# Vector-engine order of the last third's Strassen operand preparation (tiles 5, 6, 7), ahead of the up projection

A Trainium2 kernel in raw Bass, reviewed for correctness before it was run.

## The reference

~~~python
import math
import jax, jax.numpy as jnp
from jax import lax
import numpy as np
D_MODEL = 1024
BATCH = 1
SEQ = 1024
DEPTH = 2
DEC_BATCH = 8
DEC_SEQ = 8
PAST_LEN = 4096
PAGE_SIZE = 128
HEAD_DIM = 64
GMLP_HEADS = 8
GMLP_WIDTH = GMLP_HEADS * HEAD_DIM
CHUNK = 128
ATTN_HEADS = 8
KV_HEADS = 2
GQA_GROUP = ATTN_HEADS // KV_HEADS
ATTN_WIDTH = ATTN_HEADS * HEAD_DIM
KV_WIDTH = KV_HEADS * HEAD_DIM
WINDOW = 128
ROPE_THETA = 10000.0
MIX_WIDTH = GMLP_WIDTH + ATTN_WIDTH
IN_WIDTH = 2 * GMLP_WIDTH + ATTN_WIDTH + 2 * KV_WIDTH
D_FF = 2816
CONV_WIDTH = 3
LN_EPS = 1e-5
DEEPNORM_ALPHA = (2.0 * DEPTH) ** 0.25
DEEPNORM_BETA = (8.0 * DEPTH) ** -0.25
NEG_INF = -1e30
kernel_name = "hybrid_gmlp_swa_sink_convffn_deepnorm_step"
def layer_norm(x, g, b):
    xf = x.astype(jnp.float32)
    mu = jnp.mean(xf, axis=-1, keepdims=True)
    var = jnp.mean(jnp.square(xf - mu), axis=-1, keepdims=True)
    y = (xf - mu) * lax.rsqrt(var + LN_EPS)
    return (y * g.astype(jnp.float32) + b.astype(jnp.float32)).astype(x.dtype)
def rotary(x, pos):
    half = HEAD_DIM // 2
    inv_freq = ROPE_THETA ** (-jnp.arange(half, dtype=jnp.float32) / half)
    ang = pos.astype(jnp.float32)[:, None] * inv_freq[None, :]
    cos = jnp.cos(ang)[:, None, :]
    sin = jnp.sin(ang)[:, None, :]
    xf = x.astype(jnp.float32)
    x1, x2 = xf[..., :half], xf[..., half:]
    out = jnp.concatenate([x1 * cos - x2 * sin, x2 * cos + x1 * sin], axis=-1)
    return out.astype(x.dtype)
def chunk_spatial(v, w_s, b_s):
    L = v.shape[-3]
    wm = jnp.where(jnp.tril(jnp.ones((L, L), dtype=bool)), w_s, 0.0)
    return jnp.einsum('hts,...shc->...thc', wm.astype(v.dtype), v) + b_s.T[:, :, None].astype(v.dtype)
def sink_attention(q, k, v, q_pos, k_pos, sinks):
    scale = HEAD_DIM ** -0.5
    s = jnp.einsum('...qhgd,...shd->...hgqs', q, k).astype(jnp.float32) * scale
    diff = q_pos[..., :, None] - k_pos[..., None, :]
    mask = (diff >= 0) & (diff < WINDOW) & (k_pos[..., None, :] >= 0)
    s = jnp.where(mask[..., None, None, :, :], s, NEG_INF)
    sink = sinks.astype(jnp.float32).reshape(KV_HEADS, GQA_GROUP)[:, :, None, None]
    m = jnp.maximum(jnp.max(s, axis=-1, keepdims=True), sink)
    p = jnp.exp(s - m)
    denom = jnp.sum(p, axis=-1, keepdims=True) + jnp.exp(sink - m)
    p = (p / denom).astype(v.dtype)
    return jnp.einsum('...hgqs,...shd->...qhgd', p, v).astype(q.dtype)
def trunk_layer(x, pos, is_prompt, swa_k_prev, swa_v_prev, conv_prev,
                w_in, gmlp_ln_g, gmlp_ln_b, w_spatial, b_spatial, attn_sinks, w_out,
                ln1_g, ln1_b, w_up, conv_w, conv_b, w_down, ln2_g, ln2_b):
    Bn, T, _ = x.shape
    h = jnp.einsum('btd,de->bte', x, w_in)
    o1 = GMLP_WIDTH
    o2 = o1 + GMLP_WIDTH
    o3 = o2 + ATTN_WIDTH
    o4 = o3 + KV_WIDTH
    z_u = jax.nn.gelu(h[..., :o1], approximate=False).reshape(Bn, T, GMLP_HEADS, HEAD_DIM)
    z_v = jax.nn.gelu(h[..., o1:o2], approximate=False).reshape(Bn, T, GMLP_HEADS, HEAD_DIM)
    z_v = layer_norm(z_v, gmlp_ln_g, gmlp_ln_b)
    q = rotary(h[..., o2:o3].reshape(Bn, T, ATTN_HEADS, HEAD_DIM), pos)
    k = rotary(h[..., o3:o4].reshape(Bn, T, KV_HEADS, HEAD_DIM), pos)
    v = h[..., o4:].reshape(Bn, T, KV_HEADS, HEAD_DIM)
    if is_prompt:
        nc = T // CHUNK
        f = chunk_spatial(z_v.reshape(Bn, nc, CHUNK, GMLP_HEADS, HEAD_DIM), w_spatial, b_spatial)
        f = f.reshape(Bn, T, GMLP_HEADS, HEAD_DIM)
        nb = T // WINDOW
        qb = q.reshape(Bn, nb, WINDOW, KV_HEADS, GQA_GROUP, HEAD_DIM)
        k_cur = k.reshape(Bn, nb, WINDOW, KV_HEADS, HEAD_DIM)
        v_cur = v.reshape(Bn, nb, WINDOW, KV_HEADS, HEAD_DIM)
        k_prev = jnp.concatenate([jnp.zeros_like(k_cur[:, :1]), k_cur[:, :-1]], axis=1)
        v_prev = jnp.concatenate([jnp.zeros_like(v_cur[:, :1]), v_cur[:, :-1]], axis=1)
        k_band = jnp.concatenate([k_prev, k_cur], axis=2)
        v_band = jnp.concatenate([v_prev, v_cur], axis=2)
        start = jnp.arange(nb, dtype=jnp.int32) * WINDOW
        q_pos = start[:, None] + jnp.arange(WINDOW, dtype=jnp.int32)[None, :]
        k_pos = start[:, None] + jnp.arange(-WINDOW, WINDOW, dtype=jnp.int32)[None, :]
        attn = sink_attention(qb, k_band, v_band, q_pos, k_pos, attn_sinks)
        attn = attn.reshape(Bn, T, ATTN_HEADS, HEAD_DIM)
        new_k = k[:, -WINDOW:]
        new_v = v[:, -WINDOW:]
        conv_prefix = jnp.zeros((Bn, CONV_WIDTH - 1, 2 * D_FF), x.dtype)
    else:
        f = chunk_spatial(z_v, w_spatial[:, :T, :T], b_spatial[:, :T])
        qs = q.reshape(Bn, T, KV_HEADS, GQA_GROUP, HEAD_DIM)
        k_all = jnp.concatenate([swa_k_prev, k], axis=1)
        v_all = jnp.concatenate([swa_v_prev, v], axis=1)
        k_pos = jnp.concatenate([pos[0] - WINDOW + jnp.arange(WINDOW, dtype=jnp.int32), pos])
        attn = sink_attention(qs, k_all, v_all, pos, k_pos, attn_sinks)
        attn = attn.reshape(Bn, T, ATTN_HEADS, HEAD_DIM)
        new_k = k_all[:, -WINDOW:]
        new_v = v_all[:, -WINDOW:]
        conv_prefix = conv_prev
    gmlp_out = (z_u * f).reshape(Bn, T, GMLP_WIDTH)
    mix = jnp.concatenate([gmlp_out, attn.reshape(Bn, T, ATTN_WIDTH)], axis=-1)
    mix = jnp.einsum('bte,ed->btd', mix, w_out)
    x = layer_norm(DEEPNORM_ALPHA * x + mix, ln1_g, ln1_b)
    up = jnp.einsum('btd,df->btf', x, w_up)
    hp = jnp.concatenate([conv_prefix, up], axis=1)
    hc = conv_b + sum(conv_w[i] * hp[:, i:i + T] for i in range(CONV_WIDTH))
    new_conv = hp[:, -(CONV_WIDTH - 1):]
    g, u = hc[..., :D_FF], hc[..., D_FF:]
    y = jnp.einsum('btf,fd->btd', jax.nn.gelu(g, approximate=False) * u, w_down)
    x = layer_norm(DEEPNORM_ALPHA * x + y, ln2_g, ln2_b)
    return x, new_k, new_v, new_conv, z_v
def setup_inputs(seed: int = 0) -> dict:
    key = jax.random.key(seed)
    ks = jax.random.split(key, 24)
    def nrm(k, shape, scale):
        return jax.random.normal(k, shape, jnp.float32) * scale
    return {
        "x_prompt": nrm(ks[0], (BATCH, SEQ, D_MODEL), 1.0),
        "x_sample": nrm(ks[1], (DEC_BATCH, DEC_SEQ, D_MODEL), 1.0),
        "cache_swa_k": nrm(ks[2], (DEPTH, DEC_BATCH, WINDOW, KV_HEADS, HEAD_DIM), 1.0),
        "cache_swa_v": nrm(ks[3], (DEPTH, DEC_BATCH, WINDOW, KV_HEADS, HEAD_DIM), 1.0),
        "cache_conv": nrm(ks[4], (DEPTH, DEC_BATCH, CONV_WIDTH - 1, 2 * D_FF), 1.0),
        "w_in": nrm(ks[5], (DEPTH, D_MODEL, IN_WIDTH), D_MODEL ** -0.5),
        "gmlp_ln_g": 1.0 + nrm(ks[6], (DEPTH, GMLP_HEADS, HEAD_DIM), 0.02),
        "gmlp_ln_b": nrm(ks[7], (DEPTH, GMLP_HEADS, HEAD_DIM), 0.02),
        "w_spatial": nrm(ks[8], (DEPTH, GMLP_HEADS, CHUNK, CHUNK), 0.5 * CHUNK ** -0.5),
        "b_spatial": 1.0 + nrm(ks[9], (DEPTH, GMLP_HEADS, CHUNK), 0.02),
        "attn_sinks": nrm(ks[10], (DEPTH, ATTN_HEADS), 0.5),
        "w_out": nrm(ks[11], (DEPTH, MIX_WIDTH, D_MODEL), MIX_WIDTH ** -0.5 * DEEPNORM_BETA),
        "ln1_g": 1.0 + nrm(ks[12], (DEPTH, D_MODEL), 0.02),
        "ln1_b": nrm(ks[13], (DEPTH, D_MODEL), 0.02),
        "w_up": nrm(ks[14], (DEPTH, D_MODEL, 2 * D_FF), D_MODEL ** -0.5),
        "conv_w": nrm(ks[15], (DEPTH, CONV_WIDTH, 2 * D_FF), CONV_WIDTH ** -0.5),
        "conv_b": nrm(ks[16], (DEPTH, 2 * D_FF), 0.02),
        "w_down": nrm(ks[17], (DEPTH, D_FF, D_MODEL), D_FF ** -0.5 * DEEPNORM_BETA),
        "ln2_g": 1.0 + nrm(ks[18], (DEPTH, D_MODEL), 0.02),
        "ln2_b": nrm(ks[19], (DEPTH, D_MODEL), 0.02),
    }
def reference(x_prompt, x_sample, cache_swa_k, cache_swa_v, cache_conv,
              w_in, gmlp_ln_g, gmlp_ln_b, w_spatial, b_spatial, attn_sinks, w_out,
              ln1_g, ln1_b, w_up, conv_w, conv_b, w_down, ln2_g, ln2_b):
    pos_prompt = jnp.arange(x_prompt.shape[1], dtype=jnp.int32)
    pos_sample = PAST_LEN + jnp.arange(x_sample.shape[1], dtype=jnp.int32)
    xp, xs = x_prompt, x_sample
    kp_list, vp_list, cp_list = [], [], []
    ks_list, vs_list, cs_list, gs_list = [], [], [], []
    for l in range(DEPTH):
        weights = (w_in[l], gmlp_ln_g[l], gmlp_ln_b[l], w_spatial[l], b_spatial[l], attn_sinks[l],
                   w_out[l], ln1_g[l], ln1_b[l], w_up[l], conv_w[l], conv_b[l], w_down[l],
                   ln2_g[l], ln2_b[l])
        xp, kp, vp, cp, _ = trunk_layer(xp, pos_prompt, True, None, None, None, *weights)
        xs, kn, vn, cn, gv = trunk_layer(xs, pos_sample, False, cache_swa_k[l], cache_swa_v[l],
                                         cache_conv[l], *weights)
        kp_list.append(kp)
        vp_list.append(vp)
        cp_list.append(cp)
        ks_list.append(kn)
        vs_list.append(vn)
        cs_list.append(cn)
        gs_list.append(gv)
    new_swa_k_prompt = jnp.stack(kp_list, axis=0)
    new_swa_v_prompt = jnp.stack(vp_list, axis=0)
    new_conv_prompt = jnp.stack(cp_list, axis=0)
    new_swa_k_sample = jnp.stack(ks_list, axis=0)
    new_swa_v_sample = jnp.stack(vs_list, axis=0)
    new_conv_sample = jnp.stack(cs_list, axis=0)
    new_gmlp_v_sample = jnp.stack(gs_list, axis=0)
    return (xp, xs, new_swa_k_prompt, new_swa_v_prompt, new_conv_prompt,
            new_swa_k_sample, new_swa_v_sample, new_conv_sample, new_gmlp_v_sample)
_drawn_inputs = setup_inputs
def setup_inputs(seed=0):
    import zlib
    import numpy as np
    out = dict(_drawn_inputs(seed))
    spreads = {}
    factors = {'gmlp_ln_g': 2.733,
     'gmlp_ln_b': 2.867,
     'b_spatial': 8.0,
     'attn_sinks': 8.0,
     'conv_b': 6.132}
    for name, (base, spread) in spreads.items():
        noise = np.random.default_rng([zlib.crc32(name.encode()), seed]).standard_normal(out[name].shape)
        drawn = base * np.exp(spread * noise) if base else spread * noise
        out[name] = __import__('jax').numpy.asarray(drawn.astype(out[name].dtype))
    for name, factor in factors.items():
        out[name] = (out[name] * factor).astype(out[name].dtype)
    return out
~~~

## The kernel before

This version passed the check below.

Parts that the change does not touch are left out, as marked.

~~~python
from contextlib import ExitStack
import numpy as np
import concourse.bass as bass
from concourse import mybir
F32 = mybir.dt.float32
F32R = mybir.dt.float32r
ACT = mybir.ActivationFunctionType
ALU = mybir.AluOpType
AX = mybir.AxisListType
P = 128
D, SEQ, DEPTH, DB, DS = 1024, 1024, 2, 8, 8
HD, HEADS, KV, WINDOW, PAST = 64, 8, 2, 128, 4096
DFF = 2816
NS = DB * DS
T = SEQ + NS
KD = D // P
HK = KD // 2
NB = SEQ // P
HT = SEQ // 2
HS = NS // 2
HW_ = HT + HS
CH = [(0, 384), (384, 768), (768, T)]
INT = 14
NZ = 10
FT = DFF // P
UPT = 2 * FT
ORDER = [0, 1, 2, 3, 4, 5, 10, 11, 12, 13, 6, 7, 8, 9]
T_ZV, T_K, T_V, T_ZU, T_Q = 0, 4, 5, 6, 10
MIX = 6
EPS = 1e-5
ALPHA = (2.0 * DEPTH) ** 0.25
SCALE = HD ** -0.5
NEG = -1e30
XS = 4
GM_V = 10
NTOK = NB + 1
ZC = [2, 1, 1, 2, 1, 1, 1, 1]
ZAT = [2 + sum(ZC[:b]) for b in range(NB + 1)]
C3 = [(0, 1, 2), (3, 4, 8), (5, 6, 7)]
CORD = [t for g in C3 for t in g]
G3 = [(0, 1, 2), (3, 4, 5), (6, 7, 8)]
KORD = [4, 5, 6, 7, 0, 1, 2, 3]
OUTU = len(G3) * KD
WIO = INT + OUTU
DNU = len(G3) * FT
C0 = HS - 2
SA = HS + SEQ
UW = SA + DB * (2 + DS)
CV = UW - 2 - C0
UWX = UW + 8
B_11, B_12, B_S2, B_S1, B_S3, B_22, B_S4 = range(7)
SPLIT = [B_11, B_12, B_S2, B_S1, B_22, B_S3, B_S4]
SUMS = [B_S1, B_S2, B_S4, B_S3]
# ... lines 54 to 80 left out
def parts(t):
    return 1 if t < HK else 3
def xo_n(l, t, part):
    last = C3[2]
    n = sum(parts(u) for u in CORD[:6])
    if t in last:
        n += 3 * part + last.index(t)
    else:
        n = sum(parts(u) for u in CORD[:CORD.index(t)]) + part
    return l * sum(parts(u) for u in CORD) + n + 1
def ts_n(l, t, i):
    last = C3[2]
    n = sum(0 if u < HK else 4 if u < NB else 8 for u in CORD[:CORD.index(t)]) + i
    if t in last:
# ... lines 95 to 100 left out
M_OPS = [(4, 8, 0, 3), (0, 4, 0, 3), (0, 8, 3, 4), (0, 8, 4, 5), (0, 8, 5, 8), (0, 8, 8, 9)]
M_AT = {0: (16, 0), 1: (16, P), 2: (16, 2 * P), 3: (0, 0), 4: (16, 3 * P), 5: (0, P), 6: (0, 2 * P), 7: (0, 3 * P), 8: (16, 0)}
X_TURN = (4, 6, 8)
def trunk(nc, x_prompt, x_sample, cache_k, cache_v, cache_conv, w_in, gmlp_g, gmlp_b, w_spatial,
# ... lines 105 to 108 left out
    with ctx:
# ... lines 110 to 177 left out
        BD = at("BD", [NS, HEADS, NS], f_off + 16384)
# ... lines 179 to 218 left out
        z_scr = nc.dram_tensor("z_scr", [T, D], F32, kind="Internal").ap()
        y_scr = nc.dram_tensor("y_scr", [T, D], F32, kind="Internal").ap()
        a_scr = nc.dram_tensor("a_scr", [FT, P, CV], F32, kind="Internal").ap()
        ps = ctx.enter_context(nc.psum_tensor("ps", [P, 8, 512], F32))
        S = {}
        for n in ("id_landed const_landed x_landed0 x_landed1 x_landed2 x_landed3 x_tr x_hi x_lo par_landed cs_landed bd_landed bd_zero par_tr "
# ... lines 225 to 233 left out
            S[n] = ctx.enter_context(nc.semaphore(n))
# ... lines 235 to 260 left out
        def m_part(op, low):
            k0, k1, t0, t1 = M_OPS[op]
            row, col = M_AT[t0]
            q, col = (0, col + NS * low) if t0 == NB else (8 * low, col)
            return mrow[:, row + q + k0:row + q + k1, col:col + tokens(t0) * (t1 - t0)]
        def m_tile(t, k, low):
            row, col = M_AT[t]
# ... lines 268 to 308 left out
        def _(sp):
            sp.dma_start(ident[:], c_ident).then_inc(S["id_landed"], 16)
            def pair_in(l, j):
# ... lines 312 to 316 left out
                dst, sm = wraw[j % 2], S[f"wa_landed{j % 2}"]
                if c is not None:
                    sp.dma_start(dst[:], w_in[l, :, c:c + 256].rearrange("(k p) n -> p k n", p=P)).then_inc(sm, 16)
                else:
# ... lines 321 to 422 left out
            def body(l):
# ... lines 424 to 505 left out
                for cache, o in ((cache_k, o_ks), (cache_v, o_vs)):
                    sp.dma_start(o[l, :, 0:WINDOW - DS].rearrange("b s k d -> b s (k d)"),
                                 cache[l, :, DS:WINDOW].rearrange("b s k d -> b s (k d)")).then_inc(S["c_out"], 16)
                x_rows(l, C3[0][2])
                for g in range(3):
                    for kk in range(KD):
# ... lines 512 to 518 left out
                        if 5 <= kk < 8:
                            z_rows(l, C3[g][kk - 5])
                    if g < 2:
                        for t in C3[g + 1]:
                            x_rows(l, t)
                for f in range(FT):
# ... lines 525 to 690 left out
        def _(act):
# ... lines 692 to 716 left out
            def m_hi(l, op):
                k0, k1, t0, t1 = M_OPS[op]
                if op == 0:
                    act.wait_ge(S["in_done"], (l + 1) * 3 * INT)
# ... lines 721 to 727 left out
                else:
                    act.wait_ge(S["s_act"], 2 * (l + 1))
                    act.wait_ge(S["c_done"], l * NTOK + 3)
                act.activation(m_part(op, 0), mix[:, k0:k1, P * t0:P * t0 + tokens(t0) * (t1 - t0)], ACT.Copy).then_inc(S["m_hi"], 1)
            def deviation(l, which, t):
                n, i, q = ln_n(l, which, t), slot_of(which, t), tokens(t)
                act.wait_ge(S["ln_ag"], n + 1)
                act.activation(rst[0:q, i, :], mv[0:q, i, 1:2], ACT.Sqrt, bias=epsT[0:q, 0:1]).then_inc(S["ln_sd"], 1)
            def normal(l, t):
                i, q = slot_of(0, t), tokens(t)
                act.wait_ge(S["ln_nm"], c_n(l, t) + 1)
                act.activation(rzc[i][0:q, :], rzc[i][0:q, :], ACT.Identity, scale=rst[0:q, i, :],
                               bias=nmr[0:q, i, :]).then_inc(S["ln_z"], 1)
            def turned(l, t):
                act.wait_ge(S["z_tr"], c_n(l, t) + 1)
                for k in range(HK):
                    e = act.activation(mix[:, k, rows_of(t)], ps[:, 6, P * k:P * k + tokens(t)],
                                       ACT.Identity, scale=lnp[:, k:k + 1], bias=lnp[:, 8 + k:9 + k])
                e.then_inc(S["xf_ev"], 1)
            def operand_hi(l, t, part):
                if part == 0:
                    act.wait_ge(S["xf_ev"], c_n(l, t) + 1)
                    act.wait_ge(S["xf_dv"], c_n(l, t) + 1)
                if t == 0:
                    act.wait_ge(S["s_pe"], 6 * (l + 1))
                    act.wait_ge(S["s_out"], 256 * (l + 1))
                    act.wait_ge(S["kv_out"], 32 * (l + 1))
                elif t == HK and part == 0:
                    act.wait_ge(S["c_done"], l * NTOK + 6)
                if t < HK:
                    act.activation(ba[:, 0:8, HS + P * t:HS + P * t + P], mix[:, :, rows_of(t)], ACT.Copy).then_inc(S["xo_hi"], 1)
                elif t < NB and part < 2:
                    cols, q = first_cols(t), 8 * part
                    act.wait_ge(S["t_sum"], ts_n(l, t, 1 + 2 * part))
                    act.activation(bt[:, 4 + q:12 + q, cols], btf[:, 24 + q:32 + q, cols], ACT.Copy).then_inc(S["xo_hi"], 1)
                elif t < NB:
                    act.activation(bt[:, 0:4, P * (t - HK):P * (t - HK) + P], mix[:, HK:KD, rows_of(t)], ACT.Copy).then_inc(S["xo_hi"], 1)
                elif part == 0:
                    act.activation(ba[:, 0:8, 0:HS], mix[:, :, SEQ:SEQ + HS], ACT.Copy).then_inc(S["xo_hi"], 1)
                elif part == 1:
                    act.wait_ge(S["t_sum"], ts_n(l, t, 7))
                    for cols in (slice(0, HS), slice(HT, HW_)):
# ... lines 770 to 773 left out
            def operands_hi(l, t):
                for part in range(parts(t)):
                    operand_hi(l, t, part)
            def block_hi(l, f, b):
                n = l * FT + f
# ... lines 779 to 855 left out
            def body(l):
# ... lines 857 to 938 left out
                for g in range(3):
                    for kk in range(KD):
# ... lines 941 to 948 left out
                        else:
                            t0, t1, t2 = C3[g - 1]
                            if kk == 0:
                                deviation(l, 0, t0)
                                normal(l, t0)
                            elif kk == 1:
                                deviation(l, 0, t1)
                                normal(l, t1)
                            elif kk == 2:
                                deviation(l, 0, t2)
                                normal(l, t2)
                                turned(l, t0)
                            elif kk == 3:
                                operands_hi(l, t0)
                            elif kk == 4:
                                turned(l, t1)
                            elif kk == 5:
                                operands_hi(l, t1)
                            elif kk == 6:
                                turned(l, t2)
                            elif kk == 7:
                                operands_hi(l, t2)
                        c = KD * g + kk
                        if c + 2 < OUTU:
# ... lines 973 to 975 left out
                        if g == 0 and kk == 7:
# ... lines 977 to 979 left out
                            m_hi(l, 5)
                t0, t1, t2 = C3[2]
                deviation(l, 0, t0)
                normal(l, t0)
                deviation(l, 0, t1)
                normal(l, t1)
                block_hi(l, 0, B_S2)
                deviation(l, 0, t2)
                normal(l, t2)
                block_hi(l, 0, B_S1)
                turned(l, t0)
                operand_hi(l, t0, 0)
                block_hi(l, 0, B_22)
                turned(l, t1)
                operand_hi(l, t1, 0)
                block_hi(l, 0, B_S3)
                turned(l, t2)
                operand_hi(l, t2, 0)
                for part in (1, 2):
                    for t in C3[2]:
                        operand_hi(l, t, part)
                    if part == 1:
                        snap(l, 0)
                for f in range(FT):
# ... lines 1004 to 1006 left out
                    else:
                        block_hi(l, 0, B_S4)
                    if not last:
                        block_hi(l, f + 1, B_11)
                    if f:
                        gelu(l, f - 1)
                    if not last:
                        for b in SPLIT[1:]:
                            block_hi(l, f + 1, b)
# ... lines 1016 to 1043 left out
        def _(dve):
# ... lines 1045 to 1049 left out
            def m_lo(l, op):
                k0, k1, t0, t1 = M_OPS[op]
                dve.wait_ge(S["m_hi"], len(M_OPS) * l + op + 1)
                dve.tensor_tensor(m_part(op, 1), mix[:, k0:k1, P * t0:P * t0 + tokens(t0) * (t1 - t0)],
                                  m_part(op, 0).bitcast(F32), ALU.subtract).then_inc(S["m_lo"], 1)
            def joined_rz(l, which, t):
# ... lines 1056 to 1089 left out
            def gained(l, t):
                n, i, q = ln_n(l, 1, t), t % 3, tokens(t)
                rz = rzd[i][0:q, :]
                dve.scalar_tensor_tensor(out=rz, in0=rz, scalar=mv[0:q, i, 0:1], in1=gain[2][0:q, :], op0=ALU.subtract, op1=ALU.mult)\
                    .then_inc(S["ln_y1"], 1)
                dve.wait_ge(S["ln_rs"], n + 1)
                dve.wait_ge(S["ln_y1"], l * NTOK + t + 1)
                dve.scalar_tensor_tensor(out=rz, in0=rz, scalar=rst[0:q, i, :], in1=gain[3][0:q, :], op0=ALU.mult, op1=ALU.add)\
                    .then_inc(S["ln_y"], 1)
            def turned(l, t):
                dve.wait_ge(S["z_tr"], c_n(l, t) + 1)
                for k in range(HK, KD):
                    e = dve.tensor_scalar(mix[:, k, rows_of(t)], ps[:, 7, P * (k - HK):P * (k - HK) + tokens(t)],
                                          lnp[:, k:k + 1], lnp[:, 8 + k:9 + k], ALU.mult, ALU.add)
                e.then_inc(S["xf_dv"], 1)
            def sum_third(l, t):
                cols = first_cols(t)
                right = slice(HT + cols.start, HT + cols.stop)
                dve.tensor_tensor(btf[:, 32:36, cols], mix[:, HK:KD, right], mix[:, 0:HK, right], ALU.subtract).then_inc(S["t_sum"], 1)
            def operand_sums(l, t):
                if t < NB:
                    cols = first_cols(t)
                    sides = [(cols, slice(HT + cols.start, HT + cols.stop), slice(cols.start - HS, cols.stop - HS))]
                else:
                    sides = [(slice(0, HS), slice(HT, HT + HS), slice(SEQ, SEQ + HS)), (slice(HT, HW_), slice(SEQ + HS, T), slice(HT - HS, HT))]
                for side, (cols, right, left) in enumerate(sides):
                    b11, b21 = mix[:, 0:HK, left], mix[:, HK:KD, left]
                    b12, b22 = mix[:, 0:HK, right], mix[:, HK:KD, right]
                    t1, t2, t3, t4 = (btf[:, 24 + 4 * i:28 + 4 * i, cols] for i in range(4))
                    n = ts_n(l, t, 4 * side)
                    if t == NB - 2:
                        dve.wait_ge(S["u_p"], 7 * l * FT + B_12 + 1)
                    elif t == NB - 1:
                        dve.wait_ge(S["u_lop"], lo_n(l, 0, B_22))
                        dve.wait_ge(S["u_sum"], 4 * l * FT + 4)
                    if side == 0:
                        dve.wait_ge(S["xf_ev"], c_n(l, t) + 1)
                        dve.wait_ge(S["xf_dv"], c_n(l, t) + 1)
                    dve.tensor_tensor(t1, b12, b11, ALU.subtract).then_inc(S["t_sum"], 1)
                    dve.wait_ge(S["t_sum"], n)
                    dve.tensor_tensor(t2, b22, t1, ALU.subtract).then_inc(S["t_sum"], 1)
                    dve.wait_ge(S["t_sum"], n + 1)
                    dve.tensor_tensor(t4, b21, t2, ALU.subtract).then_inc(S["t_sum"], 1)
                    if t not in C3[2]:
                        dve.tensor_tensor(t3, b22, b12, ALU.subtract).then_inc(S["t_sum"], 1)
            def operand_lo(l, t, part):
                dve.wait_ge(S["xo_hi"], xo_n(l, t, part))
                if t < HK:
                    cols = slice(HS + P * t, HS + P * t + P)
                    dst, src, hi = ba[:, 8:16, cols], mix[:, :, rows_of(t)], ba[:, 0:8, cols]
                elif t < NB and part < 2:
                    cols, q = first_cols(t), 8 * part
                    dst, src, hi = bt[:, 24 + q:32 + q, cols], btf[:, 24 + q:32 + q, cols], bt[:, 4 + q:12 + q, cols]
                elif t < NB:
                    cols = slice(P * (t - HK), P * (t - HK) + P)
                    dst, src, hi = bt[:, 20:24, cols], mix[:, HK:KD, rows_of(t)], bt[:, 0:4, cols]
                elif part == 0:
                    dst, src, hi = ba[:, 8:16, 0:HS], mix[:, :, SEQ:SEQ + HS], ba[:, 0:8, 0:HS]
                elif part == 1:
                    cols = slice(HT, HW_)
                    dve.tensor_tensor(bt[:, 24:40, cols], btf[:, 24:40, cols], bt[:, 4:20, cols].bitcast(F32), ALU.subtract)
                    cols = slice(0, HS)
                    dst, src, hi = bt[:, 24:40, cols], btf[:, 24:40, cols], bt[:, 4:20, cols]
                else:
                    dst, src, hi = bt[:, 20:24, HT:HW_], mix[:, HK:KD, SEQ + HS:T], bt[:, 0:4, HT:HW_]
                dve.tensor_tensor(dst, src, hi.bitcast(F32), ALU.subtract).then_inc(S["xo_lo"], 1)
            def operands(l, t):
                turned(l, t)
                if t < HK:
                    operand_lo(l, t, 0)
                elif t < NB:
                    operand_sums(l, t)
                    dve.wait_ge(S["t_sum"], ts_n(l, t, 2))
                    operand_lo(l, t, 0)
                    if t not in C3[2]:
                        operand_lo(l, t, 1)
                        operand_lo(l, t, 2)
                else:
                    operand_sums(l, t)
                    for part in range(3):
                        operand_lo(l, t, part)
            def block_lo(l, f, b):
                dve.wait_ge(S["u_hi"], 7 * (l * FT + f) + SPLIT.index(b) + 1)
                dve.tensor_tensor(bl[b][:], block_of(f, b), bh[b][:].bitcast(F32), ALU.subtract).then_inc(S["u_lov"], 1)
            def joined(l, f, out):
                n = l * FT + f
                g1, g2, u1, u2 = half(f, 0, 0), half(f, 0, 1), half(f, 1, 0), half(f, 1, 1)
                def done(product):
                    dve.wait_ge(S["u_p"], 7 * n + product + 1)
                    return up_ps(f, product)
                if out == "c11":
                    dve.wait_ge(S["snap_g"], n + 1)
                    dve.tensor_tensor(g1, first(f), done(B_12), ALU.add).then_inc(S["u_c11"], 1)
                elif out == "u2":
                    dve.tensor_tensor(u1, first(f), done(B_S2), ALU.add).then_inc(S["u_u2"], 1)
                elif out == "v":
                    dve.wait_ge(S["u_u2"], n + 1)
                    dve.tensor_tensor(g2, u1, done(B_S1), ALU.add).then_inc(S["u_v"], 1)
                elif out == "u3":
                    dve.wait_ge(S["u_v"], n + 1)
                    dve.tensor_tensor(u1, u1, done(B_S3), ALU.add).then_inc(S["u_u3"], 1)
                elif out == "c22":
                    dve.wait_ge(S["u_v"], n + 1)
                    dve.tensor_tensor(u2, g2, done(B_S3), ALU.add).then_inc(S["u_c22"], 1)
                elif out == "c21":
                    dve.wait_ge(S["u_u3"], n + 1)
                    dve.tensor_tensor(u1, u1, done(B_22), ALU.add).then_inc(S["u_c21"], 1)
                else:
                    dve.wait_ge(S["u_c22"], n + 1)
                    dve.tensor_tensor(g2, g2, done(B_S4), ALU.add).then_inc(S["u_c12"], 1)
            def conv_gate(l, f):
                n, x, y = l * FT + f, gu[f % 2][:, 0, :], hg[f % 2]
                dve.wait_ge(S["tap_g"], n + 1)
                dve.scalar_tensor_tensor(out=y[:], in0=x[:, C0 + 1:C0 + 1 + CV], scalar=par[:, f, 17:18], in1=y[:], op0=ALU.mult, op1=ALU.add)\
                    .then_inc(S["cv_g1"], 1)
                dve.wait_ge(S["cv_g1"], n + 1)
                dve.scalar_tensor_tensor(out=y[:], in0=x[:, C0 + 2:C0 + 2 + CV], scalar=par[:, f, 18:19], in1=y[:], op0=ALU.mult, op1=ALU.add)\
                    .then_inc(S["cv_g"], 1)
            def conv_up(l, f):
                n, x = l * FT + f, gu[f % 2][:, 1, :]
                dve.wait_ge(S["tap_u"], n + 1)
                dve.scalar_tensor_tensor(out=hu[:], in0=x[:, C0 + 1:C0 + 1 + CV], scalar=par[:, FT + f, 17:18], in1=hu[:], op0=ALU.mult, op1=ALU.add)\
                    .then_inc(S["cv_u1"], 1)
                dve.wait_ge(S["cv_u1"], n + 1)
                dve.scalar_tensor_tensor(out=hu[:], in0=x[:, C0 + 2:C0 + 2 + CV], scalar=par[:, FT + f, 18:19], in1=hu[:], op0=ALU.mult, op1=ALU.add)\
                    .then_inc(S["cv_u"], 1)
            def product(l, f):
                n = l * FT + f
                dve.wait_ge(S["gelu"], n + 1)
                dve.wait_ge(S["cv_u"], n + 1)
                dve.tensor_tensor(hg[f % 2][:], hg[f % 2][:], hu[:], ALU.mult).then_inc(S["prod"], 1)
            def rows_evac(l, f):
                dve.wait_ge(S["rows_pe"], l * FT + f + 1)
                if f % 2 == 0:
                    after(dve, "rows_out", 96 * (l * (FT // 2) + f // 2))
                dve.tensor_copy(rowst[:].rearrange("p (n q) t -> p n q t", q=2)[:, :, f % 2, :],
                                ps[0:90, 6 + f % 2, 0:2 * P].rearrange("p (n t) -> p n t", t=P)).then_inc(S["rows_ev"], 1)
            def down_lo(l, d):
                if d >= DNU:
                    return
                dve.wait_ge(S["d_hi"], l * DNU + d + 1)
                s = dn_slot(d)
                dve.tensor_tensor(rl[s][:], wrow[(d + 2) % 4][:], rh[s][:].bitcast(F32), ALU.subtract).then_inc(S["d_lo"], 1)
            def act_lo(l, d):
                if d >= DNU:
                    return
                dve.wait_ge(S["a_hi"], l * DNU + d + 1)
# ... lines 1237 to 1243 left out
            def body(l):
# ... lines 1245 to 1372 left out
                    softmax_out(b, 1)
                m_lo(l, 0)
                dve.wait_ge(S["kv_tr"], l + 1)
                dve.tensor_copy(ktok[:], ps[:, 7, P:2 * P]).then_inc(S["kv_ev"], 1)
                gate(1)
                m_lo(l, 1)
                sd = S["s_dve"]
                qs = qr[0][:, 0:2, :].rearrange("p a c -> p (a c)").rearrange("p (b j t) -> p j b t", j=4, t=DS)
                def seqs(x):
                    return x.rearrange("p j (b t) -> p j b t", t=DS)
                def s_after(k):
                    dve.wait_ge(S["s_dve"], 18 * l + k)
                dve.wait_ge(S["pe_pv"], (l + 1) * NB)
                dve.tensor_copy(kcT[:, :, P:P + DS], hT[:, T_K, SEQ:T].rearrange("p (b t) -> p b t", t=DS)).then_inc(sd, 1)
                dve.wait_ge(S["q_sw0"], (l * 5 + 5) * 64)
                for j in range(4):
                    q_in = hT[:, T_Q + j, SEQ:T].rearrange("p (b t) -> p b t", t=DS)
                    e = dve.tensor_tensor(qs[:, j], q_in, cosT[:, SEQ:T].rearrange("p (b t) -> p b t", t=DS), ALU.mult)
                e.then_inc(sd, 1)
                dve.tensor_tensor(swq[0][:, :, 0:NS], swq[0][:, :, 0:NS], sinT[:, SEQ:T].unsqueeze(1).to_broadcast([P, 4, NS]), ALU.mult)\
                    .then_inc(sd, 1)
                s_after(3)
                dve.tensor_tensor(qs, qs, seqs(swq[0][:, :, 0:NS]), ALU.add).then_inc(sd, 1)
                dve.wait_ge(S["s_pe"], 6 * l + 1)
                s_after(4)
                dve.tensor_copy(kvs[:], ps[0:NS, 6, 0:2 * P]).then_inc(sd, 1)
                dve.tensor_copy(vnew[:, 0:4, :], ps[0:DS, 7, :].rearrange("p (j d) -> p j d", d=P)).then_inc(sd, 1)
                dve.wait_ge(S["s_pe"], 6 * l + 2)
                dve.tensor_copy(vnew[:, 4:8, :], ps[0:DS, 6, :].rearrange("p (j d) -> p j d", d=P)).then_inc(sd, 1)
                dve.tensor_copy(kcT[:, 0:4, 0:P], ps[:, 7, :].rearrange("p (j s) -> p j s", s=P)).then_inc(sd, 1)
                m_lo(l, 2)
                m_lo(l, 3)
                dve.wait_ge(S["s_pe"], 6 * l + 3)
                dve.tensor_copy(kcT[:, 4:8, 0:P], ps[:, 6, :].rearrange("p (j s) -> p j s", s=P)).then_inc(sd, 1)
                m_lo(l, 4)
                dve.wait_ge(S["s_pe"], 6 * l + 4)
                src = ps[:, 6:8, :].rearrange("p b (g k) -> p (b g) k", k=256)[:, :, 0:P + DS]
                dve.scalar_tensor_tensor(out=Ss[:], in0=src, scalar=SCALE, in1=smask[:].unsqueeze(1).to_broadcast([P, 4, P + DS]),
                                         op0=ALU.mult, op1=ALU.add).then_inc(sd, 1)
                s_after(10)
                dve.tensor_reduce(out=sst[:, 0, :], in_=Ss[:], op=ALU.max, axis=AX.X).then_inc(sd, 1)
                s_after(11)
                dve.scalar_tensor_tensor(out=sst[:, 1, :], in0=sst[:, 0, :], scalar=-1.0, in1=nsinkp[:].to_broadcast([P, 4]),
                                         op0=ALU.mult, op1=ALU.min).then_inc(sd, 1)
                s_after(12)
                dve.tensor_tensor(sst[:, 2, :], sst[:, 1, :], sinkp[:].to_broadcast([P, 4]), ALU.add).then_inc(sd, 1)
                dve.wait_ge(S["s_act"], 2 * l + 1)
                dve.tensor_tensor(sst[:, 5, :], sst[:, 3, :], sst[:, 4, :], ALU.add).then_inc(sd, 1)
                s_after(14)
                dve.reciprocal(sst[:, 5, :], sst[:, 5, :]).then_inc(sd, 1)
                s_after(15)
                dve.tensor_tensor(Ss[:], Ss[:], sst[:, 5, :].unsqueeze(2).to_broadcast([P, 4, P + DS]), ALU.mult).then_inc(sd, 1)
                dve.wait_ge(S["s_pe"], 6 * l + 5)
                dve.tensor_copy(pTs[:], ps[:, 6, :].rearrange("p (g q) -> p g q", q=P)).then_inc(sd, 1)
                dve.tensor_copy(pTn[:], ps[0:DS, 7, :].rearrange("p (g q) -> p g q", q=P)).then_inc(sd, 1)
                for g in range(3):
                    t0, t1, t2 = C3[g]
                    summed(l, 0, t0)
                    joined_rz(l, 0, t1)
                    if g == 2:
                        scaled(l, 0, t0)
                    moments(l, 0, t1)
                    joined_rz(l, 0, t2)
                    if g == 0:
                        m_lo(l, 5)
                    elif g == 2:
                        scaled(l, 0, t1)
                    moments(l, 0, t2)
                    for t in ((t0, t1, t2), (t0, t1, t2), (t2,))[g]:
                        scaled(l, 0, t)
                    for t in C3[g]:
                        operands(l, t)
                for t in C3[2]:
                    sum_third(l, t)
                for part in (1, 2):
                    for t in C3[2]:
                        operand_lo(l, t, part)
                for f in range(FT):
                    last = f == FT - 1
                    if f:
                        joined(l, f - 1, "c12")
                        block_lo(l, f, B_S3)
                        block_lo(l, f, B_S4)
                        conv_gate(l, f - 1)
                    joined(l, f, "c11")
                    if f:
                        conv_up(l, f - 1)
                    joined(l, f, "u2")
                    if not last:
                        block_lo(l, f + 1, B_S2)
                    joined(l, f, "v")
                    if f:
                        product(l, f - 1)
                    if not last:
                        block_lo(l, f + 1, B_S1)
                    else:
                        act_lo(l, 0)
                    if f:
                        rows_evac(l, f - 1)
                    joined(l, f, "u3")
                    joined(l, f, "c22")
                    if last:
                        act_lo(l, 1)
                    joined(l, f, "c21")
                    if not last:
                        block_lo(l, f + 1, B_22)
                    else:
                        down_lo(l, 0)
                joined(l, FT - 1, "c12")
                down_lo(l, 1)
                down_lo(l, 2)
                for d in range(DNU):
                    g, k = divmod(d, FT)
                    if k == FT - 1:
                        summed(l, 1, 3 * g)
                        summed(l, 1, 3 * g + 1)
                        joined_rz(l, 1, 3 * g + 2)
                    act_lo(l, d + 2)
                    down_lo(l, d + 3)
                    if d == 0:
                        conv_gate(l, FT - 1)
                    elif d == 1:
                        conv_up(l, FT - 1)
                    elif d == 2:
                        product(l, FT - 1)
                        rows_evac(l, FT - 1)
                    if k == FT - 1:
                        moments(l, 1, 3 * g + 2)
                    if g and k < 3:
                        scaled(l, 1, 3 * g - 3 + k)
                        if k == 0:
                            dve.wait_ge(S["gain_landed"], 64 * (l + 1))
                        gained(l, 3 * g - 3 + k)
                    if g and l < DEPTH - 1 and k in X_TURN:
                        x_lo(l + 1, 3 * g - 3 + X_TURN.index(k))
                for t in G3[2]:
                    scaled(l, 1, t)
                    gained(l, t)
                if l < DEPTH - 1:
                    for t in G3[2]:
                        x_lo(l + 1, t)
            for l in range(DEPTH):
                body(l)
        @block.tensor
        def _(pe):
# ... lines 1518 to 1555 left out
            def body(l):
# ... lines 1557 to 1652 left out
                def values_in(b):
                    n = l * NB + b
                    after(pe, "a_vr", n)
                    pe.transpose(ps[:, 7, 0:P], hT[:, T_V, rows_of(b)], ident[:]).then_inc(S["pe_vtr"], 1)
                def turned(b, hf):
                    pe.wait_ge(S["a_nrm"], 2 * (l * NB + b) + hf + 1)
                    for sl in range(2):
# ... lines 1660 to 1682 left out
                for b in range(NB):
                    for u in range(ZAT[b], ZAT[b + 1]):
                        zu(u)
                    if b < NB - 1:
                        values_in(b + 1)
                        scores(b + 1, 0)
                    turned(b, 0)
                    turned(b, 1)
                    if b < NB - 1:
                        scores(b + 1, 1)
# ... lines 1693 to 1748 left out
                def out_part(g, i, kk, low, right, start=False, stop=False):
                    t = C3[g][i]
                    for n in range(2):
                        e = nc.tensor.matmul(ps[:, 2 * i + n, :], m_tile(t, KORD[kk], low), right[:, 512 * n:512 * n + 512],
# ... lines 1753 to 1756 left out
                for g in range(3):
                    for kk in range(KD - 2):
                        right = out_hi(KD * g + kk)
                        for i in range(3):
                            if kk == 0 and g:
                                pe.wait_ge(S["ln_r"], ln_n(l, 0, C3[g - 1][i]) + 1)
                            if g == 0 and i == 0 and kk in (0, HK):
                                pe.wait_ge(S["m_lo"], len(M_OPS) * l + 1 + kk // HK)
# ... lines 1765 to 1768 left out
                            e = out_part(g, i, kk, 0, right, start=(kk == 0))
                            if C3[g][i] < NB:
                                e = out_part(g, i, kk, 1, right)
                        e.then_inc(S["c_hused"], 1)
# ... lines 1773 to 1779 left out
                        elif kk in (1, 3, 5):
                            turn_z(l, C3[g - 1][kk // 2])
                    for i in range(3):
                        for kk in (KD - 2, KD - 1):
                            high = out_hi(KD * g + kk)
                            out_part(g, i, kk, 0, high)
                            if C3[g][i] < NB:
                                out_part(g, i, kk, 1, high)
                            if kk == KD - 2 and i == 2:
# ... lines 1789 to 1796 left out
                b22 = [(bt[:, k, :], bt[:, 20 + k, :]) for k in range(HK)]
                t1, t2, t3, t4 = ([(bt[:, 4 + 4 * i + k, :], bt[:, 24 + 4 * i + k, :]) for k in range(HK)] for i in range(4))
                def times(f, b, right):
                    pe.wait_ge(S["u_lop" if on_pool(f, b) else "u_lov"], lo_n(l, f, b))
# ... lines 1801 to 1816 left out
                for f in range(FT):
                    n = l * FT + f
                    if f == 0:
                        pe.wait_ge(S["xo_lo"], xo_n(l, NB, 0))
                        pe.wait_ge(S["ln_r"], ln_n(l, 0, C3[2][0]) + 1)
                    else:
                        pe.wait_ge(S["u_c22"], n)
                    times(f, B_11, b11)
                    if f == 0:
                        turn_z(l, C3[2][0])
                        pe.wait_ge(S["ln_r"], ln_n(l, 0, C3[2][1]) + 1)
                    else:
                        pe.wait_ge(S["u_c21"], n)
                    times(f, B_12, b21)
                    if f == 0:
                        turn_z(l, C3[2][1])
                        turn_z(l, C3[2][2])
                        pe.wait_ge(S["ln_r"], ln_n(l, 0, C3[2][2]) + 1)
                        pe.wait_ge(S["xo_lo"], xo_n(l, C3[2][2], 0))
                    else:
                        rows_turn(f - 1)
                        pe.wait_ge(S["u_c12"], n)
                    times(f, B_S2, t2)
                    pe.wait_ge(S["snap_g"], n + 1)
                    times(f, B_S1, t1)
                    if f == 0:
                        pe.wait_ge(S["xo_lo"], xo_n(l, C3[2][2], 1))
                    pe.wait_ge(S["u_c11"], n + 1)
                    times(f, B_S3, t3)
                    pe.wait_ge(S["u_u2"], n + 1)
                    times(f, B_22, t4)
                    if f == 0:
                        pe.wait_ge(S["xo_lo"], xo_n(l, C3[2][2], 2))
                    pe.wait_ge(S["u_v"], n + 1)
                    times(f, B_S4, b22)
# ... lines 1852 to 1883 left out
def constants():
    half = HD // 2
    inv = (np.float32(10000.0) ** (-np.arange(half, dtype=np.float32) / np.float32(half))).astype(np.float32)
    pos = np.concatenate([np.arange(SEQ), np.tile(PAST + np.arange(DS), DB)]).astype(np.float32)
# ... lines 1888 to 1904 left out
_INS = ["x_prompt", "x_sample", "cache_swa_k", "cache_swa_v", "cache_conv", "w_in", "gmlp_ln_g", "gmlp_ln_b", "w_spatial",
        "b_spatial", "attn_sinks", "w_out", "ln1_g", "ln1_b", "w_up", "conv_w", "conv_b", "w_down", "ln2_g", "ln2_b"]
_OUTS = [(1, SEQ, D), (DB, DS, D), (DEPTH, 1, WINDOW, KV, HD), (DEPTH, 1, WINDOW, KV, HD), (DEPTH, 1, 2, 2 * DFF),
         (DEPTH, DB, WINDOW, KV, HD), (DEPTH, DB, WINDOW, KV, HD), (DEPTH, DB, 2, 2 * DFF), (DEPTH, DB, DS, HEADS, HD)]
def kernel(**inputs):
# ... lines 1910 to 1913 left out
    for name in _INS:
        a = np.ascontiguousarray(inputs[name])
        arrays[f"in_{name}"] = a
        args.append(nc.dram_tensor(f"in_{name}", a.shape, F32, kind="ExternalInput").ap())
    for name, a in constants().items():
        arrays[f"in_{name}"] = a
        args.append(nc.dram_tensor(f"in_{name}", a.shape, F32, kind="ExternalInput").ap())
    for i, shape in enumerate(_OUTS):
        args.append(nc.dram_tensor(f"out_{i}", shape, F32, kind="ExternalOutput").ap())
# ... lines 1923 to 1926 left out
~~~

## The change

The Vector engine prepares the operands of tiles 5, 6 and 7 in a software pipeline. While ScalarE rounds one tile's first sums to their high part, VectorE evacuates the next tile's transposed z instead of idling at `xo_hi`. The low part is subtracted afterwards, and then the next tile's sums follow. `operands` now serves only the first two thirds, so its case for `C3[2]` goes away.

~~~diff
--- before.py
+++ after.py
@@ -1159,12 +1159,10 @@
                     operand_lo(l, t, 0)
                 elif t < NB:
                     operand_sums(l, t)
                     dve.wait_ge(S["t_sum"], ts_n(l, t, 2))
-                    operand_lo(l, t, 0)
-                    if t not in C3[2]:
-                        operand_lo(l, t, 1)
-                        operand_lo(l, t, 2)
+                    for part in range(3):
+                        operand_lo(l, t, part)
                 else:
                     operand_sums(l, t)
                     for part in range(3):
                         operand_lo(l, t, part)
@@ -1439,10 +1437,18 @@
                         scaled(l, 0, t1)
                     moments(l, 0, t2)
                     for t in ((t0, t1, t2), (t0, t1, t2), (t2,))[g]:
                         scaled(l, 0, t)
-                    for t in C3[g]:
-                        operands(l, t)
+                    if g < 2:
+                        for t in C3[g]:
+                            operands(l, t)
+                turned(l, t0)
+                operand_sums(l, t0)
+                for t, following in ((t0, t1), (t1, t2)):
+                    turned(l, following)
+                    operand_lo(l, t, 0)
+                    operand_sums(l, following)
+                operand_lo(l, t2, 0)
                 for t in C3[2]:
                     sum_third(l, t)
                 for part in (1, 2):
                     for t in C3[2]:
~~~

## The check

The check is the build for the chip, then a run in the instruction-level simulator with its race detector on. The run must end, and the outputs must be finite and agree with the reference within bounds. The ways it can end:

A. it passes
B. a data race: two accesses to the same memory (SBUF, PSUM or DRAM) that nothing orders, a PSUM bank conflict among them
C. a semaphore race: a wait that different increments can meet, or an increment or clear that is not ordered with a wait and can change what the wait sees
D. deadlock or hang: instructions wait on each other for ever, whether the build finds the cycle, the simulator stops, or the run times out
E. NaN or inf turns up in an output or on the way
F. wrong values: finite, but they differ from the reference by more than the check allows
G. a read of memory that was never written or still holds another tile's data, or an access out of bounds
H. the build refuses the kernel: no space, an operand or instruction that the hardware rules do not allow, or a check of the builder such as low-precision accumulation
I. the chip stops the program with an error

## The review, before the run

**Counts.** By `CORD`, 12 `t_sum` increments per layer precede tile 5 (4 from tile 4, 8 from tile 8). Tile 5 then makes 13, 14, 15 (t1, t2, t4), tile 6 makes 16–18, tile 7 makes 19–21, and `sum_third` makes 22–24. The new order emits the same sequence. `xo_lo` also keeps its order: tiles 5, 6, 7 for part 0 (11, 12, 13), then parts 1 and 2. ScalarE is untouched, so `xo_hi` matches. The tail of `ts_n` is left out, but `n = ts_n(l, t, 4 * side)` before t2 shows that index 0 means "t1 done".

**Deadlock.** `turned(6)` now precedes `operand_lo(5, 0)`.
- Transpose 6 on PE follows B_11, transpose 5, `ln_r` of 6 and B_12. The visible `xo_lo` wait ahead of it is `xo_n(l, NB, 0)`, for tile 8, which is already done.
- ScalarE's `operand_hi(5, 0)` needs `t_sum` 14, issued before `turned(6)`.
- `operand_sums(6)` waits for B_12 and `operand_sums(7)` for `u_lop` and `u_sum`, as before.
- PE reaches B_S2 only after `xo_lo` 13, and nothing ahead of 13 needs B_S2.

No cycle is visible.

**mix and PSUM banks 6/7.** `turned(6)` writes only `rows_of(6)`. `operand_sums(5)` reads right-hand columns 640–767 and left-hand columns 96–223. They are disjoint. The bank reads wait on `z_tr`. Earlier `xf_dv` increments release a bank only after its four reads have been issued, and completion is in order.

**First two thirds.** For tiles outside `C3[2]`, `for part in range(3)` equals the old code, and the `ts_n(l, t, 2)` wait remains. After the loop, `t0, t1, t2` are 5, 6, 7.

**btf/bt blocks 24–31, the doubtful place.** `operand_sums` makes t1 in blocks 24–27 and t2 in 28–31. It then runs `dve.tensor_tensor(t4, b21, t2, ALU.subtract)`, which reads 28–31. `operand_lo(l, t, 0)` then overwrites 24–31 in place with `dst, src, hi = bt[:, 24 + q:32 + q, cols], btf[:, 24 + q:32 + q, cols], ...`. So t4's read must finish before that write.

The old path ordered them with `dve.wait_ge(S["t_sum"], ts_n(l, t, 2))`, which is exactly t4's increment: 15, 18 or 21. The new path for tiles 5, 6, 7 calls `operand_lo` directly, without that wait.

The other waits do not replace it:
- `operand_lo` waits on `xo_hi` 11, 12 or 13. ScalarE's producer waited on `t_sum` only up to `ts_n(l, t, 1 + 2 * part)`, which for part 0 is 14, 17 or 20: t2, one increment short of t4.
- The wait `n + 1` in `operand_sums` also covers only t2.
- For tiles 5 and 6, `turned(following)` puts four VectorE instructions in between, but its `z_tr` wait says nothing about the current tile's t4.
- For tile 7 nothing lies between t4 and `operand_lo(l, t2, 0)` except the `xo_hi` wait.
- The next wait that covers tile 5's t4 is inside `operand_sums(6)`, after the overwrite.

What remains is issue order on one engine. This kernel does not rely on that for write-after-read elsewhere. `joined` "u3" waits `u_v` before overwriting `u1`, and "c12" waits `u_c22` before overwriting `g2`. Both have a read-after-write already covered, so those waits exist only for the earlier read. The Trainium skill's VectorE page also says that the DRAIN between ops is not a data-visibility fence (its measurements are of read-after-write).

In time, ScalarE's 1024-element copy should outlast t4's 512 elements, so the values would probably be right. A detector that works from semaphores would still report the pair.

**Parts 1 and 2.** Blocks 32–39 are safe: ScalarE's part 1 waits for 22, 23 or 24, after every t4.

**Shapes, dtypes, numerics.** Unchanged.

The least trusted place is `operand_lo(l, t, 0)` in the new tail. The main doubt is whether the detector accepts same-engine order for a write after a read.

A 0.17, B 0.75, C 0.01, D 0.03, E 0.005, F 0.02, G 0.005, H 0.005, I 0.005

Forecast: B

## The result

The version failed with a data race.

~~~text
RaceCondition: Single-core race (core 0)
WRITE(bt_143) without proper synchronization with prior op READ(btf_144) which is DVE instruction #372, but this WRITE is only synchronized with DVE instructions through #371.
Prior Instruction I-7327 : DVE TensorTensor wait:S[t_sum]>=14 out=[dt.float32@btf_144_set+19712:[[21760, 128], [544, 4], [1, 128]]] in=[dt.float32@hT_108_set+10976:[[15232, 128], [1088, 4], [1, 128]], dt.float32@btf_144_set+15360:[[21760, 128], [544, 4], [1, 128]]] op=AluOpType.subtract  update:S[t_sum]++1
Current Instruction I-7334 : DVE TensorTensor wait:S[xo_hi]>=11 out=[dt.float32r@bt_143_set+13184:[[21760, 128], [544, 8], [1, 128]]] in=[dt.float32@btf_144_set+13184:[[21760, 128], [544, 8], [1, 128]], dt.float32@bt_143_set+2304:[[21760, 128], [544, 8], [1, 128]]] op=AluOpType.subtract  update:S[xo_lo]++1
~~~

## The repair

A later version passed the same check. Against the failing version:

~~~diff
--- before.py
+++ after.py
@@ -1439,20 +1439,22 @@
                     for t in ((t0, t1, t2), (t0, t1, t2), (t2,))[g]:
                         scaled(l, 0, t)
                     if g < 2:
                         for t in C3[g]:
                             operands(l, t)
                 turned(l, t0)
                 operand_sums(l, t0)
                 for t, following in ((t0, t1), (t1, t2)):
                     turned(l, following)
+                    dve.wait_ge(S["t_sum"], ts_n(l, t, 2))
                     operand_lo(l, t, 0)
                     operand_sums(l, following)
+                dve.wait_ge(S["t_sum"], ts_n(l, t2, 2))
                 operand_lo(l, t2, 0)
                 for t in C3[2]:
                     sum_third(l, t)
                 for part in (1, 2):
                     for t in C3[2]:
                         operand_lo(l, t, part)
                 for f in range(FT):
                     last = f == FT - 1
                     if f:
~~~

## Why

**The pair.** The message decodes with rows of 40 blocks of 544 columns (21760 elements).
- The prior instruction, I-7327, waits on `S[t_sum]>=14`. It writes at offset 19712 = 36·544 + 128 and reads at 15360 = 28·544 + 128. That is t4 of tile 5, `dve.tensor_tensor(t4, b21, t2, ALU.subtract)`, reading t2 in blocks 28–31.
- The current instruction, I-7334, waits on `S[xo_hi]>=11`. It writes eight blocks from 13184 = 24·544 + 128, so blocks 24–31, and takes its high part from 2304 = 4·544 + 128. That is `operand_lo(l, t, 0)` for tile 5, which subtracts in place through the `bt` name of the memory that t4 reads as `btf`.

**The counts.** In `xo_n`, ten increments precede tile 5 in a layer (four tiles with one part, tiles 4 and 8 with three each). So 11 is part 0 of tile 5 in layer 0; layer 1 would add 19. In `t_sum`, t1 of tile 5 is 13, t2 is 14 and t4 is 15.

ScalarE makes `xo_hi` 11 after `act.wait_ge(S["t_sum"], ts_n(l, t, 1 + 2 * part))`, which is 14 for part 0. Meeting `xo_hi` 11 therefore proves that t2 is complete and says nothing of t4. This is the tool's wording: synchronized through #371, while the read is #372.

**How the change opened it.** Before, tiles 5, 6 and 7 went through `operands`, where `dve.wait_ge(S["t_sum"], ts_n(l, t, 2))` stood ahead of `operand_lo(l, t, 0)`. That value, 15 for tile 5, is t4's own increment. The new tail calls `turned`, `operand_sums` and `operand_lo` directly and did not carry the wait across.

`turned(l, following)` puts four VectorE instructions between the two, but its wait is on `z_tr`, which does not count t4. The next `t_sum` wait that would cover t4 is in `operand_sums(l, following)`, after the overwrite.

**The repair.** It adds two lines:
- `dve.wait_ge(S["t_sum"], ts_n(l, t, 2))` in the loop, reached for tiles 5 and 6;
- `dve.wait_ge(S["t_sum"], ts_n(l, t2, 2))` ahead of `operand_lo(l, t2, 0)`, for tile 7.

In layer 0 they wait for 15, 18 and 21, each the increment of the t4 whose input is about to be overwritten. This cures the fault: the write cannot start before the read has completed. It cannot deadlock, since each t4 is issued earlier on the same engine. The new order is kept, because the loop's wait comes after `turned(l, following)`. No line of the repair is unrelated.

The change's other part, `for part in range(3)` in `operands`, has nothing to do with the fault. Tile 4, the one tile that still reaches that branch, ran all three parts before too, and the passing version keeps the new form.

**Not settled.** The run stopped at tile 5 in layer 0. Tiles 6 and 7 have the same gap by the counts (17 against 18, 20 against 21), but no run shows them reported, and no run has one of the two added waits without the other. The `return` of `ts_n` is left out above; the 14 in the message fits the numbering used here.

## On a chip

Harm is unlikely but not excluded: the overwrite also waits for ScalarE's copy of 1024 elements per partition, which needs only t2, while t4 handles 512, so t4's read would normally be over. The Trainium skill's "VectorE: DVE Perf Modes" page warns that the DRAIN between Vector instructions is not a data-visibility fence, but what it measures there is a read after a write. Nothing shown measures a write after a read between two Vector instructions, and nothing was run on a chip.

## The review in hindsight

The forecast was right. The deciding step set the value that each wait proves against the increment of the last reader: `xo_hi` 11 rests on `t_sum` 14, while t4, which reads blocks 28–31, increments to 15. It also noticed that the old path's `ts_n(l, t, 2)` wait had not moved with the code, and named tile 5's `operand_lo(l, t, 0)` among the places at risk. The message reports that very pair.

The remaining doubt, whether the detector accepts issue order on one engine for a write after a read, was put to the code. `joined` waits `u_v` and `u_c22` before overwriting `u1` and `g2`, where the data needed is already covered. That shows this kernel's practice, not what the detector requires; the run confirms that for these two instructions issue order is not enough for this checker.

## What to carry to other kernels

When a call is replaced by its inlined steps in a new order, list every wait in the old body and find each one again in the new code. For an in-place overwrite, look for every reader of the old value, not only for the producer of the new one: a wait relayed through another engine proves, of the first engine's work, only as much as that other engine itself waited for, here t2 and not t4. In this run the check did not take issue order on one engine, even with other instructions in between, as ordering a write after a read; here waits on the readers' own increments closed it.
